# A change to a kernel

A Trainium2 kernel in raw Bass. Each change is traced through the code before it is run; then its result is given, and at the end why.

## The inputs

From the reference program:

~~~python
D_MODEL = 1024
BATCH = 1
SEQ = 1024
DEPTH = 1
DEC_BATCH = 8
DEC_SEQ = 8
PAST_LEN = 1024
PAGE_SIZE = 128
DIL_GROUPS = ((128, 1), (512, 4), (2048, 16))
N_GROUPS = 3
N_SLOTS = 8
HEAD_DIM = 64
ATT_W = N_GROUPS * N_SLOTS * HEAD_DIM
ATT_OUT = N_SLOTS * HEAD_DIM
ROPE_THETA = 10000.0
BAND_BLOCK = 128
D_CONV = D_MODEL
CONV_WIDTH = 3
PEER_HEADS = 8
PEER_N_KEYS = 128
PEER_N_EXPERTS = PEER_N_KEYS * PEER_N_KEYS
PEER_D_KEY = 256
PEER_TOPK = 16
PEER_CHUNK = 128
LN_EPS = 1e-5
DEEPNORM_ALPHA = (2.0 * DEPTH) ** 0.25
DEEPNORM_BETA = (8.0 * DEPTH) ** -0.25
N_IN = 3 * ATT_W + 3 * D_CONV + 2 * D_MODEL
NEG_INF = -1e30
kernel_name = "dilated_conv_peer_hybrid_step"
~~~

The reference program's inputs, by name, type and shape:

~~~text
x_prompt: float32 [1, 1024, 1024]
x_sample: float32 [8, 8, 1024]
cache_kv_w128: float32 [1, 8, 128, 2, 8, 64]
cache_kv_w512: float32 [1, 8, 512, 2, 8, 64]
cache_kv_w2048: float32 [1, 8, 1024, 2, 8, 64]
state_conv: float32 [1, 8, 2, 1024]
w_in: float32 [1, 1024, 9728]
conv_w: float32 [1, 3, 1024]
w_branch_attn: float32 [1, 512, 1024]
w_branch_conv: float32 [1, 1024, 1024]
w_out: float32 [1, 1024, 1024]
ln1_g: float32 [1, 1024]
ln1_b: float32 [1, 1024]
peer_w_q: float32 [1, 1024, 2048]
peer_keys_1: float32 [1, 128, 128]
peer_keys_2: float32 [1, 128, 128]
peer_u: float32 [1, 16384, 1024]
peer_v: float32 [1, 16384, 1024]
ln2_g: float32 [1, 1024]
ln2_b: float32 [1, 1024]
~~~

## The kernel

This version passes the check below. Parts that the changes do not touch are left out, as marked.

~~~python
import math
from contextlib import ExitStack
import numpy as np
import concourse.bass as bass
from concourse import mybir
from concourse.alu_op_type import AluOpType as ALU
ACT = mybir.ActivationFunctionType
F32 = mybir.dt.float32
F32R = mybir.dt.float32r
BF16 = mybir.dt.bfloat16
U32 = mybir.dt.uint32
AX = mybir.AxisListType
P = 128
D = 1024
KD = D // P
SEQ = 1024
DB, DS = 8, 8
NS = DB * DS
T = SEQ + NS
NT = (T + P - 1) // P
PT = SEQ // P
SLOTS, HD, NG = 8, 64, 3
AW = SLOTS * HD
ATT_W = NG * AW
SP = SLOTS // 2
GROUPS = ((128, 1), (512, 4), (2048, 16))
PREV = (128, 512, 1024)
CHUNKS = ((0, 384), (384, 384), (768, 320))
ALPHA = 2.0 ** 0.25
EPS = 1e-5
SCALE = HD ** -0.5
HEADS, KEYS, TOPK = 8, 128, 16
# ... lines 33 to 38 stand in the diff
    pe.matmul(out, lh, rh, start=first, stop=False)
    pe.matmul(out, lh, rl, start=False, stop=False)
    return pe.matmul(out, ll, rh, start=False, stop=last)
# ... lines 42 to 44 left out
        ps = c.enter_context(nc.psum_tensor("x_ps", [P, 2, D], F32))
# ... lines 46 to 87 left out
def prompt_attn(nc, io, k):
# ... lines 89 to 104 left out
    with ExitStack() as c:
        def sb(n, s, d=F32):
            return c.enter_context(nc.sbuf_tensor(n, s, d))
        def sem(n):
            return nc.alloc_semaphore(n)
# ... lines 110 to 114 left out
        tmp = sb("rope_tmp", [P, 2, W3])
# ... lines 116 to 120 left out
        with nc.sbuf_tensor("w_parts_k", [P, 2, KD, W3], F32R) as w2:
# ... lines 122 to 124 left out
        ps = c.enter_context(nc.psum_tensor("a_ps", [P, 8, 512], F32))
# ... lines 126 to 140 left out
        o_ready = sem("o_ready")
# ... lines 142 to 327 left out
                def turn(r, t):
                    src = qR[:, t % 2] if r == 0 else kR[:, t]
                    pe.wait_ge(rot_done, s * (2 * NT) + (r * NT + t + 1))
                    pe.wait_ge(turn_free, s * (2 * PT) + (r * PT + t + 1))
                    for g in range(NG):
                        m = pe.transpose(ps[:, 4 + t % 2, g * P:(g + 1) * P], src[:, g * P:(g + 1) * P], k["ident"][:])
                    m.then_inc(turned, 1)
# ... lines 335 to 399 left out
def sample_attn(nc, io, k):
    CT = 9
    NEW = NG * DS
# ... lines 403 to 406 left out
        def sb(n, s, d=F32):
            return c.enter_context(nc.sbuf_tensor(n, s, d))
        def sem(n):
            return nc.alloc_semaphore(n)
        C = sb("cache", [P, 2, CT, 2 * AW])
        new = sb("new", [NEW, 2, 3, AW])
# ... lines 413 to 422 left out
        ps = c.enter_context(nc.psum_tensor("b_ps", [P, 8, 512], F32))
# ... lines 424 to 438 left out
        rows = [x[0].rearrange("b r w s e -> b r (w s e)") for x in caches]
# ... lines 440 to 601 left out
            def step(b, x, more):
                scores(b, x)
                if more:
                    turn(b + 1, 1 - x)
                weigh_values(b, x, more)
# ... lines 607 to 609 left out
def conv_gates(nc, io, k):
    UNITS = (0, 2, 1, 3, 4)
    NU, NC = len(UNITS), len(CHUNKS)
    NST = 2 * DB
    CS = NST + 3
    AJ, DJ = 3 * NC, 2 * NC
    with ExitStack() as c:
        def sb(n, s, d=F32):
            return c.enter_context(nc.sbuf_tensor(n, s, d))
        def sem(n):
            return nc.alloc_semaphore(n)
        raw = sb("c_raw", [P, 2, KD, P])
        wh, wl = sb("c_wh", [P, 2, KD, P], F32R), sb("c_wl", [P, 2, KD, P], F32R)
        rows, cs, csj = sb("cs_rows", [CS, D]), sb("cs", [P, KD, CS]), sb("csj", [P, CS])
        ci, z = sb("ci", [P, T]), sb("z", [P, T])
        up, us = sb("u_prompt", [P, 2 + SEQ]), sb("u_sample", [P, DB, 2 + DS])
        gate = sb("gate", [P, 2, T])
        ulast, urows = sb("ulast", [P, KD, 2 + NST]), sb("urows", [2 + NST, D])
        ps = c.enter_context(nc.psum_tensor("c_ps", [P, 8, 512], F32))
# ... lines 629 to 769 left out
def branches(nc, io, k):
    KW = SP + KD
    NC = len(CHUNKS)
    with ExitStack() as c:
        def sb(n, s, d=F32):
            return c.enter_context(nc.sbuf_tensor(n, s, d))
        def sem(n):
            return nc.alloc_semaphore(n)
        raw = sb("r_raw", [P, KW, P])
        wh, wl = sb("r_wh", [P, 2, KW, P], F32R), sb("r_wl", [P, 2, KW, P], F32R)
        gate = sb("r_gate", [P, 2, 2, T])
# ... lines 781 to 783 left out
        ps = c.enter_context(nc.psum_tensor("r_ps", [P, 8, 512], F32))
# ... lines 785 to 788 left out
        gate_in = [sem(f"r_gate_in{x}") for x in range(2)]
# ... lines 790 to 862 left out
        def _(pe):
            pe.sem_inc(br_ready, 2 * NC)
            pe.wait_ge(att_lo, SP)
            with pe.Fori(0, KD // 2) as q:
                for x in range(2):
                    j = q * 2 + x
                    pe.wait_ge(w_lo, j + 2)
                    for y, (a, w) in enumerate(CHUNKS):
                        pe.wait_ge(br_done, j * NC + (y + 1 + NC))
                        for kk in range(SP):
                            split3(pe, ps[:, y, :w], wh[:, x, kk], wl[:, x, kk], atth[:, kk, a:a + w],
                                   attl[:, kk, a:a + w], kk == 0, kk == SP - 1)
                        for kk in range(KD):
                            o = split3(pe, ps[:, NC + y, :w], wh[:, x, SP + kk], wl[:, x, SP + kk],
# ... lines 877 to 888 stand in the diff
            return c.enter_context(nc.sbuf_tensor(f"{name}_{n}", s, F32))
        def sem(n):
            return nc.alloc_semaphore(f"{name}_{n}")
        self.gain_src, self.bias_src = gain, bias
        self.res, self.y = sb("res", [P, 2, D]), sb("y", [P, 2, D])
# ... lines 894 to 900 left out
    def load(self, sp):
        sp.dma_start(self.gain[:], self.gain_src.to_broadcast([P, D])).then_inc(self.consts, 16)
# ... lines 903 to 906 left out
    def stats(self, dve, x, n, update):
        y = self.y[:n, x]
        dve.scalar_tensor_tensor(out=y, in0=self.res[:n, x], scalar=ALPHA, in1=update, op0=ALU.mult,
                                 op1=ALU.add).then_inc(self.summed, 1)
        dve.drain()
        for a in range(2):
            dve.bn_stats(self.st[:n, x, 6 * a:6 * a + 6], y[:, 512 * a:512 * (a + 1)])
        dve.drain()
        dve.bn_aggr(self.mv[:n, x], self.st[:n, x]).then_inc(self.var_ready, 1)
# ... lines 916 to 929 left out
def mix_ln1(nc, io, k):
    WB = 4
    with ExitStack() as c:
        def sb(n, s, d=F32):
            return c.enter_context(nc.sbuf_tensor(n, s, d))
        def sem(n):
            return nc.alloc_semaphore(n)
        N = Norm(nc, c, "n1", io["ln1_g"], io["ln1_b"])
        wraw = sb("o_raw", [P, WB, D])
        wh, wl = sb("o_wh", [P, KD, D], F32R), sb("o_wl", [P, KD, D], F32R)
        raw = sb("m_raw", [P, 2, KD, P])
        mh, ml = sb("m_h", [P, 2, KD, P], F32R), sb("m_l", [P, 2, KD, P], F32R)
        ps = c.enter_context(nc.psum_tensor("m_ps", [P, 2, 2, D], F32))
# ... lines 943 to 947 left out
        h_turned, ht_hi, ht_lo = sem("h_turned"), sem("ht_hi"), sem("ht_lo")
# ... lines 949 to 960 left out
        def _(sp):
            def step(t, x, n):
# ... lines 963 to 966 left out
                if isinstance(t, int) and t == 0:
                    for kk in range(KD):
                        if kk >= WB:
                            sp.wait_ge(w_lo, kk - WB + 1)
                        sp.dma_start(wraw[:, kk % WB], io["w_out"][0, kk * P:(kk + 1) * P]).then_inc(wraw_in[kk % WB], 16)
# ... lines 972 to 974 left out
        def _(act):
            def split(t, x, n):
                act.wait_ge(tile_in[x], (t - x) * 16 + 32)
                act.wait_ge(y_ready, t + 1)
                act.activation(mh[:, x, :, :n], raw[:, x, :, :n], ACT.Copy).then_inc(m_hi, 1)
            split(0, 0, P)
            for kk in range(KD):
                act.wait_ge(wraw_in[kk % WB], 16 * (kk // WB + 1))
                act.activation(wh[:, kk], wraw[:, kk % WB], ACT.Copy).then_inc(w_hi, 1)
# ... lines 984 to 990 stand in the diff
                if not isinstance(t, int) or t:
                    turned(t - 1, 1 - x, P)
                N.root(act, t, x, n)
# ... lines 994 to 996 left out
        def _(dve):
            N.start(dve)
            dve.sem_inc(m_lo, 2)
            dve.sem_inc(ht_lo, 2)
            def split(t, x, n):
                dve.wait_ge(m_hi, t + 1)
                dve.tensor_tensor(ml[:, x, :, :n], raw[:, x, :, :n], mh[:, x, :, :n].bitcast(F32),
                                  ALU.subtract).then_inc(m_lo, 1)
            split(0, 0, P)
            for kk in range(KD):
                dve.wait_ge(w_hi, kk + 1)
# ... lines 1008 to 1016 stand in the diff
                    turned(t - 1, 1 - x, P)
                dve.wait_ge(h_stored, t + 1)
                dve.wait_ge(y_ready, t + 3)
                N.stats(dve, x, n, ps[:n, 0, x])
                N.scale(dve, t, x, n)
# ... lines 1022 to 1024 left out
        def _(pool):
            pool.sem_inc(h_stored, 2)
            pool.wait_ge(N.consts, 32)
            def step(t, x, n):
                N.affine(pool, t, x, n)
                pool.wait_ge(N.ready, t + 1)
                pool.dma_start(io["s_h"][bass.ds(t * P, n)], N.y[:n, x]).then_inc(h_out[x], 16)
                pool.wait_ge(h_out[x], (t - x) * 8 + 16)
                pool.sem_inc(h_stored, 1)
            over_tiles(pool, step)
        @block.tensor
        def _(pe):
            pe.sem_inc(y_ready, 2)
            def turn(t, x, n):
                pe.wait_ge(N.ready, t + 1)
                pe.wait_ge(ht_lo, t + 1)
                for j in range(KD):
                    m = pe.transpose(ps[:, 1, x, j * P:j * P + n], N.y[:n, x, j * P:(j + 1) * P], k["ident"][:n, :n])
                m.then_inc(h_turned, 1)
            def step(t, x, n):
                pe.wait_ge(m_lo, t + 3)
                pe.wait_ge(N.summed, t + 1)
                for a in range(2):
                    for kk in range(KD):
                        if isinstance(t, int) and t == a == 0:
                            pe.wait_ge(w_lo, kk + 1)
# ... lines 1051 to 1054 left out
                if not isinstance(t, int) or t:
                    turn(t - 1, 1 - x, P)
            over_tiles(pe, step)
# ... lines 1058 to 1064 stand in the diff
            return c.enter_context(nc.sbuf_tensor(n, s, d))
        def sem(n):
            return nc.alloc_semaphore(n)
        raw = sb("q_raw", [P, 2, KD, P])
        wh, wl = sb("q_wh", [P, 2, KD, P], F32R), sb("q_wl", [P, 2, KD, P], F32R)
# ... lines 1070 to 1082 left out
        first = sb("row_first", [P, NT, K])
# ... lines 1084 to 1086 left out
        sel = k["sel"]
        ps = c.enter_context(nc.psum_tensor("q_ps", [P, 8, 512], F32))
# ... lines 1089 to 1126 left out
        def _(act):
# ... lines 1128 to 1130 left out
            act.activation(kh[:], ps[:, 7, :2 * P].rearrange("p (x n) -> p x n", x=2), ACT.Copy).then_inc(keys_hi, 1)
            def split_w(h, x):
                act.wait_ge(raw_in[x], (h + 1) * 16)
# ... lines 1134 to 1140 stand in the diff
                        act.activation(qf[:, a:a + w], ps[:, y, :w], ACT.Copy)
                        act.activation(qh[:, x, a:a + w], ps[:, y, :w], ACT.Copy).then_inc(q_hi, 1)
                    if more:
                        split_w(h + 1, x)
            def scores(h, p):
                act.wait_ge(topped, h + 1)
                for x in range(2):
                    act.wait_ge(s_ready, h * 2 + (x + 3))
                    act.activation(s1[:, p, x, :PT], ps[:, 3:5].rearrange("p b (t n) -> p (b t) n", n=P), ACT.Copy)
                    act.activation(s1[:NS, p, x, PT], ps[:NS, 5, :P], ACT.Copy).then_inc(s_copied, 1)
# ... lines 1151 to 1165 left out
        def _(pool):
# ... lines 1167 to 1169 left out
            def split_w(h, x):
                pool.wait_ge(w_hi, h * 2 + (x + 1))
# ... lines 1172 to 1178 stand in the diff
                    if more:
                        split_w(h + 1, x)
            def look_up(h, p):
                pool.wait_ge(pos_ready, h + 1)
                pool.wait_ge(hot_free, h + 1)
                for x in range(2):
                    pool.tensor_tensor(hot[:, x], hlf[:, p, x].unsqueeze(3).to_broadcast([P, NT, K, K]),
                                       count[:].unsqueeze(1).unsqueeze(1).to_broadcast([P, NT, K, K]),
                                       ALU.subtract).then_inc(dist_ready, 1)
# ... lines 1188 to 1269 left out
        def _(pe):
# ... lines 1271 to 1273 left out
            for x in range(2):
                m = pe.transpose(ps[:, 7, x * P:(x + 1) * P], keys[:, x], k["ident"][:])
            m.then_inc(keys_turned, 1)
            pe.wait_ge(keys_lo, 1)
# ... lines 1278 to 1288 stand in the diff
                    pe.wait_ge(s_copied, h * 2 + (x + 1))
                    for t in range(NT):
                        n = rows_of(t)
                        m = split3(pe, ps[:n, 3 + t // 4, (t % 4) * P:(t % 4 + 1) * P], qh[:, x, t * P:t * P + n],
                                   ql[:, x, t * P:t * P + n], kh[:, x], kl[:, x], True, True)
                    m.then_inc(s_ready, 1)
# ... lines 1295 to 1301 stand in the diff
        def sb(n, s, d=F32):
            return c.enter_context(nc.sbuf_tensor(n, s, d))
# ... lines 1304 to 1310 stand in the diff
        ps = c.enter_context(nc.psum_tensor("g_ps", [P, 8, 512], F32))
        count_in, t_ready, t_done = sem("count_in"), sem("sel_turned"), sem("sel_copied")
# ... lines 1313 to 1324 left out
        def _(sp):
            sp.dma_start(count[:], io["c_count"]).then_inc(count_in, 16)
            sp.sem_inc(blk_free, 2)
            def step(b, x):
                sp.wait_ge(g_done, b * NGR + (NGR + RB))
                sp.dma_start(io["s_g"][b].rearrange("p i t -> p (i t)"), blk[:, x].rearrange("p i t -> p (i t)")).then_inc(blk_out[x], 16)
                sp.wait_ge(blk_out[x], (b - x) * 8 + 16)
                sp.sem_inc(blk_free, 1)
            over_blocks(sp, step)
# ... lines 1334 to 1343 stand in the diff
                    if g == 0:
                        act.wait_ge(blk_free, b + 1)
                    act.wait_ge(g_ready, b * NGR + (g + 1 + RB))
                    act.activation(blk[:, x, :, g * GT:(g + 1) * GT].rearrange("p i t -> p t i"),
                                   ps[:, g % RB].rearrange("p (t i) -> p t i", t=GT), ACT.Copy).then_inc(g_done, 1)
# ... lines 1349 to 1356 stand in the diff
                    dve.tensor_tensor(hot[:, g % RB], count[:].unsqueeze(1).unsqueeze(1).to_broadcast([P, 2, GT, P]),
                                      selT[:, 0:2, bass.ds(b * GB + g * GT, GT)].unsqueeze(3).to_broadcast([P, 2, GT, P]),
                                      ALU.is_equal).then_inc(hot_ready, 1)
# ... lines 1360 to 1366 stand in the diff
                    pool.tensor_tensor(hot[:, g % RB, 1], hot[:, g % RB, 1],
                                       selT[:, 2, bass.ds(b * GB + g * GT, GT)].unsqueeze(2).to_broadcast([P, GT, P]),
                                       ALU.mult).then_inc(hot_weighed, 1)
# ... lines 1370 to 1381 stand in the diff
                for g in range(NGR):
                    pe.wait_ge(hot_weighed, b * NGR + (g + 1))
                    pe.wait_ge(g_done, b * NGR + (g + 1))
                    for y in range(GT):
                        m = pe.matmul(ps[:, g % RB, y * P:(y + 1) * P], hot[:, g % RB, 0, y], hot[:, g % RB, 1, y],
                                      start=True, stop=True)
                    m.then_inc(g_ready, 1)
# ... lines 1389 to 1397 stand in the diff
        def sem(n):
            return nc.alloc_semaphore(n)
# ... lines 1400 to 1409 stand in the diff
        v_in = [sem(f"v_in{x}") for x in range(2)]
        gate_in = [sem(f"xg_in{x}") for x in range(2)]
        u_turned = sem("u_turned")
        u_hi, u_lo = sem("u_hi"), sem("u_lo")
        a_ready = sem("a_ready")
        gelu_done = sem("gelu_done")
        c_done = sem("c_done")
# ... lines 1417 to 1578 stand in the diff
        f_ready = sem("f_ready")
        y_out = [sem(f"y_out{x}") for x in range(2)]
        y_stored = sem("y_stored")
        block = c.enter_context(nc.Block())
# ... lines 1583 to 1598 stand in the diff
        def _(dve):
# ... lines 1600 to 1608 stand in the diff
        def _(pool):
            pool.sem_inc(y_stored, 2)
            pool.wait_ge(N.consts, 32)
            def step(t, x, n):
                N.affine(pool, t, x, n)
                pool.wait_ge(N.ready, t + 1)
# ... lines 1615 to 1633 stand in the diff
    scratch("s_qkv", (3, NG, DB, DS, AW))
    scratch("s_att", (SP, P, T))
# ... lines 1636 to 1642 stand in the diff
        done = 0
        def phase(f, *more):
            nonlocal done
            done += 1
            if done <= phases:
                f(nc, io, k, *more)
        mixer_sems = nc.snapshot_sems()
        with ExitStack() as mixer:
# ... lines 1651 to 1655 left out
            with ExitStack() as conv:
                for n in ("cvh", "cvl"):
                    k[n] = conv.enter_context(nc.sbuf_tensor(n, [P, KD, T], F32R))
# ... lines 1659 to 1674 stand in the diff
            @block.scalar
# ... lines 1676 to 1685 left out
def shape_constants():
# ... lines 1687 to 1707 left out
    new = [visible(t - np.arange(DS)[None, :], g) for g in range(NG)]
# ... lines 1709 to 1720 left out
    arrays, io = {}, {}
# ... lines 1722 to 1724 left out
        io[name] = nc.dram_tensor(f"in_{name}_dram", a.shape, _mybir.dt.from_np(a.dtype), kind="ExternalInput").ap()
    for name, a in shape_constants().items():
        arrays[f"in_{name}_dram"] = a
        io[name] = nc.dram_tensor(f"in_{name}_dram", a.shape, _mybir.dt.from_np(a.dtype), kind="ExternalInput").ap()
    for name, shape in _OUTS:
        io[name] = nc.dram_tensor(f"out_{name}_dram", shape, _mybir.dt.float32, kind="ExternalOutput").ap()
# ... lines 1731 to 1733 left out
~~~

## The check

Each version is built for the chip and then run in the instruction-level simulator with its race detector on. The run must end, and the outputs must be finite and agree with the reference within bounds. A version can fail by a data race, a semaphore race, a deadlock, NaN or inf, wrong values, a read of memory that it has not written, or a refusal by the build. The simulator fills memory that was never written with NaN and refuses most reads of bytes that still belong to an earlier tile. The race detector takes semaphore waits and drains, with what follows from them, as order. Queue order serves between TensorE's matmuls and transposes, except in the row-tile case below; on another engine it does not order a compute instruction's write after an earlier compute instruction's read, whatever the distance. It also counts as data races, when nothing orders them, two engines on one PSUM bank and 32-partition quadrant, reads included; two matmuls from different row tiles of one tiling mode into one bank and quadrant; and two Pool instructions in which different Q7 cores both read or both write the same 16 partitions, the cores being counted from each operand's start partition. A wait on an engine's compute instruction covers its earlier compute instructions. Most reads of SBUF or PSUM bytes last written under another tensor's name are refused, padding included.

## Change 1, to the kernel above

~~~diff
--- before.py
+++ after.py
@@ -33,6 +33,14 @@
 NEG = -1e30
 LOW = -3.0e38
 C_CONV = 3 * ATT_W
+GTILES = 4
+TA = GTILES * P
+TB = T - TA
+HCHUNKS = ((0, TA), (TA, TB // 2), (TA + TB // 2, TB // 2))
+def h_cols(k, which, kk, a, n):
+    if a < TA:
+        return k["hA" + which][:, kk, a:a + n]
+    return k["hB" + which][:, kk, a - TA:a - TA + n]
 def rows_of(t):
     return min(P, T - P * t)
 def split3(pe, out, lh, ll, rh, rl, first, last):
@@ -877,12 +885,8 @@
                                        k["cvh"][:, kk, a:a + w], k["cvl"][:, kk, a:a + w], kk == 0, kk == KD - 1)
                         o.then_inc(br_ready, 1)
 def over_tiles(eng, step):
-    step(0, 0, P)
-    with eng.Fori(0, (NT - 3) // 2) as q:
-        step(q * 2 + 1, 1, P)
-        step(q * 2 + 2, 0, P)
-    step(NT - 2, (NT - 2) % 2, P)
-    step(NT - 1, (NT - 1) % 2, NS)
+    for t in range(NT):
+        step(t, t % 2, rows_of(t))
 class Norm:
     def __init__(self, nc, c, name, gain, bias):
         def sb(n, s):
@@ -984,7 +988,7 @@
             act.wait_ge(N.eps_ready, 1)
             def turned(t, x, n):
                 act.wait_ge(h_turned, t + 1)
-                act.activation(k["hTh"][:, :, bass.ds(t * P, n)],
+                act.activation(h_cols(k, "h", slice(None), t * P, n),
                                ps[:, 1, x].rearrange("p (j n) -> p j n", j=KD)[:, :, :n], ACT.Copy).then_inc(ht_hi, 1)
             def step(t, x, n):
                 split_next(split, t, x)
@@ -1008,9 +1012,9 @@
                 dve.tensor_tensor(wl[:, kk], wraw[:, kk % WB], wh[:, kk].bitcast(F32), ALU.subtract).then_inc(w_lo, 1)
             def turned(t, x, n):
                 dve.wait_ge(ht_hi, t + 1)
-                at = bass.ds(t * P, n)
-                dve.tensor_tensor(k["hTl"][:, :, at], ps[:, 1, x].rearrange("p (j n) -> p j n", j=KD)[:, :, :n],
-                                  k["hTh"][:, :, at].bitcast(F32), ALU.subtract).then_inc(ht_lo, 1)
+                dve.tensor_tensor(h_cols(k, "l", slice(None), t * P, n),
+                                  ps[:, 1, x].rearrange("p (j n) -> p j n", j=KD)[:, :, :n],
+                                  h_cols(k, "h", slice(None), t * P, n).bitcast(F32), ALU.subtract).then_inc(ht_lo, 1)
             def step(t, x, n):
                 split_next(split, t, x)
                 if not isinstance(t, int) or t:
@@ -1058,7 +1062,7 @@
             turn(NT - 1, (NT - 1) % 2, NS)
 def retrieve(nc, io, k):
     K = TOPK
-    NC = len(CHUNKS)
+    NC = len(HCHUNKS)
     NU = 2 * HEADS
     with ExitStack() as c:
         def sb(n, s, d=F32):
@@ -1134,7 +1138,7 @@
                 act.activation(wh[:, x], raw[:, x], ACT.Copy).then_inc(w_hi, 1)
             def queries(h, more=True):
                 for x in range(2):
-                    for y, (a, w) in enumerate(CHUNKS):
+                    for y, (a, w) in enumerate(HCHUNKS):
                         act.wait_ge(q_ready, h * (2 * NC) + (x * NC + y + 1 + 2 * NC))
                         act.wait_ge(s_ready, h * 2 + (x + 1))
                         act.wait_ge(q_lo, h * (2 * NC) + (x * NC + y + 1))
@@ -1172,7 +1176,7 @@
                 pool.tensor_tensor(wl[:, x], raw[:, x], wh[:, x].bitcast(F32), ALU.subtract).then_inc(w_lo, 1)
             def queries(h, more=True):
                 for x in range(2):
-                    for y, (a, w) in enumerate(CHUNKS):
+                    for y, (a, w) in enumerate(HCHUNKS):
                         pool.wait_ge(q_hi, h * (2 * NC) + (x * NC + y + 1 + NC))
                         pool.tensor_tensor(ql[:, x, a:a + w], qf[:, a:a + w], qh[:, x, a:a + w].bitcast(F32),
                                            ALU.subtract).then_inc(q_lo, 1)
@@ -1278,11 +1282,11 @@
             with pe.Fori(0, HEADS) as h:
                 for x in range(2):
                     pe.wait_ge(w_lo, h * 2 + (x + 3))
-                    for y, (a, w) in enumerate(CHUNKS):
+                    for y, (a, w) in enumerate(HCHUNKS):
                         pe.wait_ge(q_hi, h * (2 * NC) + (x * NC + y + 1))
                         for kk in range(KD):
-                            m = split3(pe, ps[:, y, :w], wh[:, x, kk], wl[:, x, kk], k["hTh"][:, kk, a:a + w],
-                                       k["hTl"][:, kk, a:a + w], kk == 0, kk == KD - 1)
+                            m = split3(pe, ps[:, y, :w], wh[:, x, kk], wl[:, x, kk], h_cols(k, "h", kk, a, w),
+                                       h_cols(k, "l", kk, a, w), kk == 0, kk == KD - 1)
                         m.then_inc(q_ready, 1)
                 for x in range(2):
                     pe.wait_ge(q_lo, h * (2 * NC) + ((x + 2) * NC))
@@ -1295,7 +1299,9 @@
 GB = 64
 GT = 4
 def build_gates(nc, io, k):
-    NB = T // GB
+    NB = TB // GB
+    TILES = range(GTILES, NT)
+    NTB = len(TILES)
     NGR = GB // GT
     RB = 4
     with ExitStack() as c:
@@ -1304,7 +1310,8 @@
         def sem(n):
             return nc.alloc_semaphore(n)
         sel = k["sel"]
-        selT = sb("selT", [P, 3, T])
+        selT = sb("selT", [P, 3, TB])
+        eidf = sb("eid_f", [P, GTILES, P])
         count = sb("count", [P, P])
         hot = sb("hot", [P, RB, 2, GT, P])
         blk = sb("gate_block", [P, 2, P, GB])
@@ -1334,10 +1341,10 @@
         @block.scalar
         def _(act):
             act.sem_inc(g_done, RB)
-            for t in range(NT):
+            for y, t in enumerate(TILES):
                 n = rows_of(t)
-                act.wait_ge(t_ready, t + 1)
-                act.activation(selT[:, :, t * P:t * P + n], ps[:, 4 + t % 2, :3 * P].rearrange("p (w n) -> p w n", w=3)[:, :, :n],
+                act.wait_ge(t_ready, y + 1)
+                act.activation(selT[:, :, y * P:y * P + n], ps[:, 4 + y % 2, :3 * P].rearrange("p (w n) -> p w n", w=3)[:, :, :n],
                                ACT.Copy).then_inc(t_done, 1)
             def step(b, x):
                 for g in range(NGR):
@@ -1349,8 +1356,13 @@
             over_blocks(act, step)
         @block.vector
         def _(dve):
+            dve.scalar_tensor_tensor(out=eidf[:], in0=sel[:, 0, :GTILES], scalar=float(KEYS), in1=sel[:, 1, :GTILES],
+                                     op0=ALU.mult, op1=ALU.add)
+            dve.tensor_copy(k["gsel"][:], sel[:, 2, :GTILES])
+            dve.drain()
+            dve.tensor_copy(k["eid"][:], eidf[:])
             dve.wait_ge(count_in, 16)
-            dve.wait_ge(t_done, NT)
+            dve.wait_ge(t_done, NTB)
             def step(b, x):
                 for g in range(NGR):
                     dve.wait_ge(g_ready, b * NGR + (g + 1))
@@ -1360,7 +1372,7 @@
             over_blocks(dve, step)
         @block.gpsimd
         def _(pool):
-            pool.wait_ge(t_done, NT)
+            pool.wait_ge(t_done, NTB)
             def step(b, x):
                 for g in range(NGR):
                     pool.wait_ge(hot_ready, b * NGR + (g + 1))
@@ -1370,12 +1382,12 @@
             over_blocks(pool, step)
         @block.tensor
         def _(pe):
-            for t in range(NT):
+            for y, t in enumerate(TILES):
                 n = rows_of(t)
-                if t >= 2:
-                    pe.wait_ge(t_done, t - 1)
+                if y >= 2:
+                    pe.wait_ge(t_done, y - 1)
                 for w in range(3):
-                    m = pe.transpose(ps[:, 4 + t % 2, w * P:w * P + n], sel[:n, w, t], k["ident"][:n, :n])
+                    m = pe.transpose(ps[:, 4 + y % 2, w * P:w * P + n], sel[:n, w, t], k["ident"][:n, :n])
                 m.then_inc(t_ready, 1)
             pe.sem_inc(g_ready, RB)
             def step(b, x):
@@ -1389,9 +1401,12 @@
             over_blocks(pe, step)
 def experts(nc, io, k):
     NPAIR = KEYS // 2
-    NB = T // GB
-    NC = len(CHUNKS)
-    HD2 = KD // 2
+    NB = TB // GB
+    CW = TB // 2
+    HB = 8
+    NHB = GTILES * P // HB
+    TAIL = 2
+    RING = 6
     with ExitStack() as c:
         def sb(n, s, d=F32):
             return c.enter_context(nc.sbuf_tensor(n, s, d))
@@ -1400,10 +1415,15 @@
         uraw, vraw = sb("u_raw", [P, 2, D]), sb("v_raw", [P, 2, D])
         uh, ul = sb("u_h", [P, KD, P], F32R), sb("u_l", [P, KD, P], F32R)
         vh, vl = sb("v_h", [P, 2, D], F32R), sb("v_l", [P, 2, D], F32R)
-        ch, cl = sb("coef_h", [P, 4, T], F32R), sb("coef_l", [P, 4, T], F32R)
+        ch, cl = sb("coef_h", [P, 4, TB], F32R), sb("coef_l", [P, 4, TB], F32R)
         gate = sb("x_gate", [P, 2, NB, 2, GB])
-        tmp = sb("x_tmp", [P, 2, T])
+        tmp = sb("x_tmp", [P, 2, TB])
         acc = k["acc"]
+        urow, vrow = sb("u_row", [P, RING, D]), sb("v_row", [P, RING, D])
+        hrow, frow = sb("h_row", [P, 2, D]), sb("f_row", [P, 2, D])
+        dots, gelud, coef = sb("dots", [P, 2, HB]), sb("gelud", [P, 2, HB]), sb("g_coef", [P, 2, HB])
+        eid = k["eid"][:].rearrange("p t c -> p (t c)")
+        gsel = k["gsel"][:].rearrange("p t c -> p (t c)")
         ps = c.enter_context(nc.psum_tensor("e_ps", [P, 8, 512], F32))
         psT = ps[:, 0:2].rearrange("p b n -> p (b n)")
         u_in = [sem(f"u_in{x}") for x in range(2)]
@@ -1417,162 +1437,261 @@
         v_hi, v_lo = sem("v_hi"), sem("v_lo")
         o_ready = sem("xo_ready")
         o_added = sem("o_added")
+        urow_in = [sem(f"urow_in{x}") for x in range(RING)]
+        vrow_in = [sem(f"vrow_in{x}") for x in range(RING)]
+        hrow_in = [sem(f"hrow_in{x}") for x in range(2)]
+        dotted, weighed = sem("dotted"), sem("weighed")
+        row_gelu, row_coef = sem("row_gelu"), sem("row_coef")
+        f_out = [sem(f"f_out{x}") for x in range(2)]
         block = c.enter_context(nc.Block())
         u_view = io["peer_u"][0].rearrange("(p i) d -> i p d", i=KEYS)
         v_view = io["peer_v"][0].rearrange("(p i) d -> i p d", i=KEYS)
         g_view = io["s_g"].rearrange("b p (i w) t -> i p b (w t)", w=2)
-        def over_pairs(eng, step):
-            step(0, 0, False)
-            with eng.Fori(0, (NPAIR - 2) // 2) as q:
-                step(q * 2 + 1, 1, True)
-                step(q * 2 + 2, 0, True)
-            step(NPAIR - 1, 1, True)
+        def spans_of(p):
+            return (2 * p, 2 * p + 1) if p < TAIL else (p + TAIL,)
         @block.sync
         def _(sp):
-            def step(p, x, values):
+            def load_h(t):
+                if t >= 2:
+                    sp.wait_ge(dotted, P * (t - 1))
+                sp.dma_start(hrow[:, t % 2], io["s_h"][t * P:(t + 1) * P]).then_inc(hrow_in[t % 2], 16)
+            def store_f(t):
+                sp.wait_ge(weighed, P * (t + 1))
+                sp.dma_start(io["s_f"][t * P:(t + 1) * P], frow[:, t % 2]).then_inc(f_out[t % 2], 16)
+            load_h(0)
+            load_h(1)
+            for p in range(NPAIR):
                 for w in range(2):
-                    sp.wait_ge(u_turned, p * 2 + (w + 1))
-                    sp.dma_start(uraw[:, w], u_view[p * 2 + w]).then_inc(u_in[w], 16)
-                sp.wait_ge(c_done, p * 2 + 2)
-                sp.dma_start(gate[:, x].rearrange("p b w t -> p b (w t)"), g_view[p]).then_inc(gate_in[x], 16)
+                    e = 2 * p + w
+                    if e >= 2:
+                        sp.wait_ge(u_turned, e - 1)
+                    sp.dma_start(uraw[:, w], u_view[e]).then_inc(u_in[w], 16)
+                if p >= 2:
+                    sp.wait_ge(c_done, 2 * (p - 1))
+                sp.dma_start(gate[:, p % 2].rearrange("p b w t -> p b (w t)"), g_view[p]).then_inc(gate_in[p % 2], 16)
                 for w in range(2):
-                    sp.wait_ge(v_lo, p * 2 + (w + 1))
-                    sp.dma_start(vraw[:, w], v_view[p * 2 + w]).then_inc(v_in[w], 16)
-            over_pairs(sp, step)
+                    if p >= 1:
+                        sp.wait_ge(v_lo, 2 * (p - 1) + w + 1)
+                    sp.dma_start(vraw[:, w], v_view[2 * p + w]).then_inc(v_in[w], 16)
+                t, at = divmod(p, NPAIR // GTILES)
+                if at == 4 and 1 <= t < GTILES - 1:
+                    load_h(t + 1)
+                if at == 4 and t >= 1:
+                    store_f(t - 1)
+            store_f(GTILES - 1)
+            for x in range(2):
+                sp.wait_ge(f_out[x], 16 * (GTILES // 2))
         @block.scalar
         def _(act):
-            act.sem_inc(gelu_done, NC)
             def split_u(e):
-                act.wait_ge(u_turned, e + 3)
-                act.wait_ge(a_ready, e * NC + NC)
+                act.wait_ge(u_turned, e + 1)
+                if e >= 1:
+                    act.wait_ge(a_ready, e)
                 act.activation(uh[:], psT.rearrange("p (k n) -> p k n", k=KD), ACT.Copy).then_inc(u_hi, 1)
-            def gelu(e, w):
-                for y, (a, n) in enumerate(CHUNKS):
-                    act.wait_ge(a_ready, e * NC + (y + 1 + NC))
-                    if y == 0:
-                        act.wait_ge(c_done, e + 3)
-                    act.activation(tmp[:, w, a:a + n], ps[:, 2 + y, :n], ACT.Gelu).then_inc(gelu_done, 1)
+            def gelu(e):
+                act.wait_ge(a_ready, e + 1)
+                if e >= 2:
+                    act.wait_ge(c_done, e - 1)
+                act.activation(tmp[:, e % 2].rearrange("p (y n) -> p y n", y=2), ps[:, 2:4, :CW],
+                               ACT.Gelu).then_inc(gelu_done, 1)
             def split_v(p):
-                act.wait_ge(o_ready, (p + 1) * (KD * NC))
+                if p >= 1:
+                    act.wait_ge(o_ready, KD * p)
                 for w in range(2):
-                    act.wait_ge(v_in[w], (p + 1) * 16)
+                    act.wait_ge(v_in[w], 16 * (p + 1))
                     act.activation(vh[:, w], vraw[:, w], ACT.Copy).then_inc(v_hi, 1)
-            def step(p, x, values):
-                for w in range(2):
-                    if w == 0 and values:
-                        split_v(p - 1)
-                    gelu(p * 2 + w, w)
-                    if not (isinstance(p, int) and p * 2 + w == KEYS - 1):
-                        split_u(p * 2 + w + 1)
+            def gelu_rows(s):
+                act.wait_ge(dotted, HB * (s + 1))
+                if s >= 2:
+                    act.wait_ge(row_coef, s - 1)
+                act.activation(gelud[:, s % 2], dots[:, s % 2], ACT.Gelu).then_inc(row_gelu, 1)
             split_u(0)
-            over_pairs(act, step)
+            for p in range(NPAIR):
+                if p >= 1:
+                    split_v(p - 1)
+                gelu(2 * p)
+                split_u(2 * p + 1)
+                for s in (spans_of(p - 1) if p >= TAIL else ()):
+                    if TAIL < s < NHB:
+                        gelu_rows(s)
+                if p < TAIL:
+                    for s in spans_of(p):
+                        gelu_rows(s)
+                gelu(2 * p + 1)
+                if p < NPAIR - 1:
+                    split_u(2 * p + 2)
             split_v(NPAIR - 1)
         @block.gpsimd
         def _(pool):
-            pool.sem_inc(c_done, 4)
-            def step(p, x, values):
+            def coefs(e):
+                p, w = divmod(e, 2)
+                s = 2 * (p % 2) + w
+                if w == 0:
+                    pool.wait_ge(gate_in[p % 2], 16 * (p // 2 + 1))
+                pool.wait_ge(gelu_done, e + 1)
+                if p >= 2:
+                    pool.wait_ge(o_ready, KD * (p - 1))
+                t3 = tmp[:, w].rearrange("p (b t) -> p b t", t=GB)
+                pool.tensor_tensor(t3, t3, gate[:, p % 2, :, w], ALU.mult)
+                pool.drain()
+                pool.tensor_copy(ch[:, s], tmp[:, w])
+                pool.drain()
+                pool.tensor_tensor(cl[:, s], tmp[:, w], ch[:, s].bitcast(F32), ALU.subtract).then_inc(c_done, 1)
+            def fetch_u(r):
+                if r >= RING:
+                    pool.wait_ge(dotted, r - RING + 1)
+                pool.indirect_dma_start(urow[:, r % RING], None, io["peer_u"][0],
+                                        bass.IndirectOffsetOnAxis(ap=eid[:, r:r + 1], axis=0)).then_inc(urow_in[r % RING], 16)
+            def fetch_v(r):
+                if r >= RING:
+                    pool.wait_ge(weighed, r - RING + 1)
+                pool.indirect_dma_start(vrow[:, r % RING], None, io["peer_v"][0],
+                                        bass.IndirectOffsetOnAxis(ap=eid[:, r:r + 1], axis=0)).then_inc(vrow_in[r % RING], 16)
+            def fetch(s, half):
+                for x in range(half * HB // 2, (half + 1) * HB // 2):
+                    if s < NHB:
+                        fetch_u(s * HB + x)
+                    if s >= TAIL:
+                        fetch_v((s - TAIL) * HB + x)
+            for p in range(NPAIR):
+                *first, last = spans_of(p)
+                for s in first:
+                    fetch(s, 0)
+                    fetch(s, 1)
                 for w in range(2):
-                    e, s = p * 2 + w, 2 * x + w
-                    if w == 0:
-                        pool.wait_ge(gate_in[x], (p - x) * 8 + 16)
-                    pool.wait_ge(gelu_done, e * NC + 2 * NC)
-                    if values:
-                        pool.wait_ge(o_ready, p * (KD * NC))
-                    t3 = tmp[:, w].rearrange("p (b t) -> p b t", t=GB)
-                    pool.tensor_tensor(t3, t3, gate[:, x, :, w], ALU.mult)
-                    pool.drain()
-                    pool.tensor_copy(ch[:, s], tmp[:, w])
-                    pool.drain()
-                    pool.tensor_tensor(cl[:, s], tmp[:, w], ch[:, s].bitcast(F32), ALU.subtract).then_inc(c_done, 1)
-            over_pairs(pool, step)
+                    fetch(last, w)
+                    coefs(2 * p + w)
         @block.vector
         def _(dve):
-            dve.memset(acc[:], 0.0)
-            dve.sem_inc(u_lo, 1)
-            dve.sem_inc(v_lo, 2)
-            dve.sem_inc(o_added, NC)
             def split_u(e):
                 dve.wait_ge(u_hi, e + 1)
                 dve.tensor_tensor(ul[:], psT.rearrange("p (k n) -> p k n", k=KD), uh[:].bitcast(F32),
                                   ALU.subtract).then_inc(u_lo, 1)
-            def split_v(p):
-                for w in range(2):
-                    dve.wait_ge(v_hi, p * 2 + (w + 1))
-                    dve.tensor_tensor(vl[:, w], vraw[:, w], vh[:, w].bitcast(F32), ALU.subtract).then_inc(v_lo, 1)
-            def add(p, ds):
-                for d in ds:
-                    for y, (a, n) in enumerate(CHUNKS):
-                        dve.wait_ge(o_ready, p * (KD * NC) + (d * NC + y + 1 + KD * NC))
-                        dve.tensor_tensor(acc[:, d, a:a + n], ps[:, 5 + y, :n], acc[:, d, a:a + n],
-                                          ALU.add).then_inc(o_added, 1)
-            def step(p, x, values):
-                for w in range(2):
-                    d = w * HD2
-                    if w == 0 and values:
-                        split_v(p - 1)
-                    if values:
-                        add(p - 1, [d])
-                    if not (isinstance(p, int) and p * 2 + w == KEYS - 1):
-                        split_u(p * 2 + w + 1)
-                    if values:
-                        add(p - 1, [d + 1])
-                    if values:
-                        add(p - 1, [d + 2, d + 3])
+            def split_v(p, w):
+                dve.wait_ge(v_hi, 2 * p + w + 1)
+                dve.tensor_tensor(vl[:, w], vraw[:, w], vh[:, w].bitcast(F32), ALU.subtract).then_inc(v_lo, 1)
+            def add(p, d):
+                out = acc[:, d].rearrange("p (y n) -> p y n", y=2)
+                new = ps[:, 4 + 2 * (d % 2):6 + 2 * (d % 2), :CW]
+                dve.wait_ge(o_ready, KD * p + d + 1)
+                if p == 0:
+                    dve.tensor_copy(out, new).then_inc(o_added, 1)
+                else:
+                    dve.tensor_tensor(out, new, out, ALU.add).then_inc(o_added, 1)
+            def dot(s, x):
+                r, t = s * HB + x, s * HB // P
+                if r % P == 0:
+                    dve.wait_ge(hrow_in[t % 2], 16 * (t // 2 + 1))
+                if x == 0 and s >= 2:
+                    dve.wait_ge(row_gelu, s - 1)
+                dve.wait_ge(urow_in[r % RING], 16 * (r // RING + 1))
+                dve.tensor_tensor_reduce(urow[:, r % RING], urow[:, r % RING], hrow[:, t % 2], 1.0, 0.0, ALU.mult, ALU.add,
+                                         dots[:, s % 2, x:x + 1]).then_inc(dotted, 1)
+            def weigh(s, x):
+                r, t = s * HB + x, s * HB // P
+                f = frow[:, t % 2]
+                dve.wait_ge(vrow_in[r % RING], 16 * (r // RING + 1))
+                if r % P == 0:
+                    if t >= 2:
+                        dve.wait_ge(f_out[t % 2], 16 * (t // 2))
+                    dve.tensor_scalar(f, vrow[:, r % RING], coef[:, s % 2, x:x + 1], None, ALU.mult).then_inc(weighed, 1)
+                else:
+                    dve.scalar_tensor_tensor(out=f, in0=vrow[:, r % RING], scalar=coef[:, s % 2, x:x + 1], in1=f,
+                                             op0=ALU.mult, op1=ALU.add).then_inc(weighed, 1)
+            def weights(s):
+                dve.wait_ge(row_gelu, s + 1)
+                dve.tensor_tensor(coef[:, s % 2], gelud[:, s % 2], gsel[:, s * HB:(s + 1) * HB],
+                                  ALU.mult).then_inc(row_coef, 1)
+            def rows(s, a, b):
+                for x in range(a, b):
+                    if s < NHB:
+                        dot(s, x)
+                    if s >= TAIL:
+                        dve.drain()
+                        weigh(s - TAIL, x)
+                if b == HB and 1 <= s <= NHB:
+                    weights(s - 1)
             split_u(0)
-            over_pairs(dve, step)
-            split_v(NPAIR - 1)
-            add(NPAIR - 1, range(KD))
+            for p in range(NPAIR):
+                *first, last = spans_of(p)
+                for s in first:
+                    rows(s, 0, HB)
+                if p >= 1:
+                    split_v(p - 1, 0)
+                    split_v(p - 1, 1)
+                rows(last, 0, 1)
+                if p >= 1:
+                    add(p - 1, 0)
+                split_u(2 * p + 1)
+                for d in (1, 2, 3):
+                    if p >= 1:
+                        add(p - 1, d)
+                    if d > 1:
+                        rows(last, d - 1, d)
+                rows(last, 3, 6)
+                if p >= 1:
+                    add(p - 1, 4)
+                if p < NPAIR - 1:
+                    split_u(2 * p + 2)
+                for d in (5, 6, 7):
+                    if p >= 1:
+                        add(p - 1, d)
+                    if d > 5:
+                        rows(last, d, d + 1)
+            for w in range(2):
+                split_v(NPAIR - 1, w)
+            for d in range(KD):
+                add(NPAIR - 1, d)
         @block.tensor
         def _(pe):
-            pe.sem_inc(u_turned, 2)
-            pe.sem_inc(a_ready, NC)
-            pe.sem_inc(o_ready, KD * NC)
-            def turn(e, w, p):
-                pe.wait_ge(u_in[w], (p + 1) * 16)
-                pe.wait_ge(u_lo, e + 1)
+            def turn(e):
+                pe.wait_ge(u_in[e % 2], 16 * (e // 2 + 1))
+                if e >= 1:
+                    pe.wait_ge(u_lo, e)
                 for j in range(KD):
-                    m = pe.transpose(psT[:, j * P:(j + 1) * P], uraw[:, w, j * P:(j + 1) * P], k["ident"][:])
+                    m = pe.transpose(psT[:, j * P:(j + 1) * P], uraw[:, e % 2, j * P:(j + 1) * P], k["ident"][:])
                 m.then_inc(u_turned, 1)
             def activations(e):
-                pe.wait_ge(u_lo, e + 2)
-                for y, (a, n) in enumerate(CHUNKS):
-                    pe.wait_ge(gelu_done, e * NC + (y + 1))
+                pe.wait_ge(u_lo, e + 1)
+                if e >= 1:
+                    pe.wait_ge(gelu_done, e)
+                for y in range(2):
                     for kk in range(KD):
-                        m = split3(pe, ps[:, 2 + y, :n], uh[:, kk], ul[:, kk], k["hTh"][:, kk, a:a + n],
-                                   k["hTl"][:, kk, a:a + n], kk == 0, kk == KD - 1)
-                    m.then_inc(a_ready, 1)
-            def values(p, x, half):
+                        m = split3(pe, ps[:, 2 + y, :CW], uh[:, kk], ul[:, kk], k["hBh"][:, kk, y * CW:(y + 1) * CW],
+                                   k["hBl"][:, kk, y * CW:(y + 1) * CW], kk == 0, kk == KD - 1)
+                m.then_inc(a_ready, 1)
+            def values(p, half):
                 if half == 0:
-                    pe.wait_ge(v_lo, p * 2 + 4)
-                    pe.wait_ge(c_done, p * 2 + 6)
-                for d in range(half * HD2, (half + 1) * HD2):
-                    for y, (a, n) in enumerate(CHUNKS):
-                        pe.wait_ge(o_added, p * (KD * NC) + (d * NC + y + 1))
+                    pe.wait_ge(v_lo, 2 * p + 2)
+                    pe.wait_ge(c_done, 2 * p + 2)
+                for d in range(half * KD // 2, (half + 1) * KD // 2):
+                    if p * KD + d >= 2:
+                        pe.wait_ge(o_added, p * KD + d - 1)
+                    for y in range(2):
                         for w in range(2):
-                            s = 2 * x + w
-                            m = split3(pe, ps[:, 5 + y, :n], vh[:, w, d * P:(d + 1) * P], vl[:, w, d * P:(d + 1) * P],
-                                       ch[:, s, a:a + n], cl[:, s, a:a + n], w == 0, w == 1)
-                        m.then_inc(o_ready, 1)
-            turn(0, 0, 0)
-            def step(p, x, vals):
+                            s = 2 * (p % 2) + w
+                            m = split3(pe, ps[:, 4 + 2 * (d % 2) + y, :CW], vh[:, w, d * P:(d + 1) * P],
+                                       vl[:, w, d * P:(d + 1) * P], ch[:, s, y * CW:(y + 1) * CW],
+                                       cl[:, s, y * CW:(y + 1) * CW], w == 0, w == 1)
+                    m.then_inc(o_ready, 1)
+            turn(0)
+            for p in range(NPAIR):
                 for w in range(2):
-                    e = p * 2 + w
+                    e = 2 * p + w
                     activations(e)
-                    if w == 0:
-                        turn(e + 1, 1, p)
-                    elif not (isinstance(p, int) and p == NPAIR - 1):
-                        turn(e + 1, 0, p + 1)
-                    if vals:
-                        values(p - 1, 1 - x, w)
-            over_pairs(pe, step)
-            values(NPAIR - 1, 1, 0)
-            values(NPAIR - 1, 1, 1)
+                    if e < KEYS - 1:
+                        turn(e + 1)
+                    if p >= 1:
+                        values(p - 1, w)
+            values(NPAIR - 1, 0)
+            values(NPAIR - 1, 1)
 def ln2_out(nc, io, k):
     with ExitStack() as c:
         def sem(n):
             return nc.alloc_semaphore(n)
         N = Norm(nc, c, "n2", io["ln2_g"], io["ln2_b"])
         stage = c.enter_context(nc.sbuf_tensor("f_stage", [P, 2, KD, P], F32))
+        frow = c.enter_context(nc.sbuf_tensor("f_in_row", [P, 2, D], F32))
         ps = c.enter_context(nc.psum_tensor("f_ps", [P, 2, D], F32))
         h_in = [sem(f"h_in{x}") for x in range(2)]
         staged = sem("staged")
@@ -1583,16 +1702,22 @@
         @block.sync
         def _(sp):
             N.load(sp)
-            def step(t, x, n):
+            for t in range(NT):
+                x, n = t % 2, rows_of(t)
                 sp.wait_ge(N.summed, t + 1)
-                sp.dma_start(N.res[:n, x], io["s_h"][bass.ds(t * P, n)]).then_inc(h_in[x], 16)
-            over_tiles(sp, step)
+                sp.dma_start(N.res[:n, x], io["s_h"][t * P:t * P + n]).then_inc(h_in[x], 16)
+                if t < GTILES:
+                    sp.dma_start(frow[:n, x], io["s_f"][t * P:t * P + n]).then_inc(h_in[x], 16)
+        def loaded(t):
+            return sum(2 if u < GTILES else 1 for u in range(t % 2, t + 1, 2))
         @block.scalar
         def _(act):
             act.wait_ge(N.eps_ready, 1)
             def step(t, x, n):
-                act.wait_ge(f_ready, t + 1)
-                act.activation(stage[:, x, :, :n], k["acc"][:, :, bass.ds(t * P, n)], ACT.Copy).then_inc(staged, 1)
+                if t >= GTILES:
+                    if t >= GTILES + 2:
+                        act.wait_ge(f_ready, t - GTILES - 1)
+                    act.activation(stage[:, x, :, :n], k["acc"][:, :, t * P - TA:t * P - TA + n], ACT.Copy).then_inc(staged, 1)
                 N.root(act, t, x, n)
             over_tiles(act, step)
         @block.vector
@@ -1600,9 +1725,10 @@
             N.start(dve)
             def step(t, x, n):
                 dve.wait_ge(y_stored, t + 1)
-                dve.wait_ge(h_in[x], (t - x) * 8 + 16)
-                dve.wait_ge(f_ready, t + 3)
-                N.stats(dve, x, n, ps[:n, x])
+                dve.wait_ge(h_in[x], 16 * loaded(t))
+                if t >= GTILES:
+                    dve.wait_ge(f_ready, t - GTILES + 1)
+                N.stats(dve, x, n, ps[:n, x] if t >= GTILES else frow[:n, x])
                 N.scale(dve, t, x, n)
             over_tiles(dve, step)
         @block.gpsimd
@@ -1615,19 +1741,18 @@
                 dst = io["o_y_prompt"][0].rearrange("(t p) d -> t p d", p=P)[t] if n == P else \
                     io["o_y_sample"].rearrange("b s d -> (b s) d")
                 pool.dma_start(dst, N.y[:n, x]).then_inc(y_out[x], 16)
-                pool.wait_ge(y_out[x], (t - x) * 8 + 16)
+                pool.wait_ge(y_out[x], 16 * (t // 2 + 1))
                 pool.sem_inc(y_stored, 1)
             over_tiles(pool, step)
         @block.tensor
         def _(pe):
-            pe.sem_inc(f_ready, 2)
-            def step(t, x, n):
-                pe.wait_ge(staged, t + 1)
+            for t in range(GTILES, NT):
+                x, n = t % 2, rows_of(t)
+                pe.wait_ge(staged, t - GTILES + 1)
                 pe.wait_ge(N.summed, t + 1)
                 for j in range(KD):
                     m = pe.transpose(ps[:n, x, j * P:(j + 1) * P], stage[:, x, j, :n], k["ident"][:])
                 m.then_inc(f_ready, 1)
-            over_tiles(pe, step)
 def program(nc, io, phases=99):
     def scratch(name, shape):
         io[name] = nc.dram_tensor(name, shape, F32).ap()
@@ -1636,7 +1761,8 @@
     scratch("s_gate", (2, KD, P, T))
     scratch("s_merged", (KD, P, T))
     scratch("s_h", (T, D))
-    scratch("s_g", ((T + GB - 1) // GB, P, KEYS, GB))
+    scratch("s_g", (TB // GB, P, KEYS, GB))
+    scratch("s_f", (TA, D))
     with ExitStack() as c:
         k = {"ident": c.enter_context(nc.sbuf_tensor("ident", [P, P], F32)),
              "cache_moved": c.enter_context(nc.semaphore("cache_moved"))}
@@ -1659,16 +1785,20 @@
                 phase(conv_gates)
                 phase(branches)
         with ExitStack() as peer:
-            for n in ("hTh", "hTl"):
-                k[n] = peer.enter_context(nc.sbuf_tensor(n, [P, KD, T], F32R))
-            phase(mix_ln1)
-            nc.clear_and_free_semaphores(nc.allocated_since(mixer_sems))
-            nc.all_engine_barrier()
+            for n in ("hBh", "hBl"):
+                k[n] = peer.enter_context(nc.sbuf_tensor(n, [P, KD, TB], F32R))
+            k["eid"] = peer.enter_context(nc.sbuf_tensor("eid", [P, GTILES, P], U32))
+            k["gsel"] = peer.enter_context(nc.sbuf_tensor("gsel", [P, GTILES, P], F32))
             with ExitStack() as ret:
+                for n in ("hAh", "hAl"):
+                    k[n] = ret.enter_context(nc.sbuf_tensor(n, [P, KD, TA], F32R))
+                phase(mix_ln1)
+                nc.clear_and_free_semaphores(nc.allocated_since(mixer_sems))
+                nc.all_engine_barrier()
                 k["sel"] = ret.enter_context(nc.sbuf_tensor("sel", [P, 3, NT, P], F32))
                 phase(retrieve)
                 phase(build_gates)
-            k["acc"] = peer.enter_context(nc.sbuf_tensor("acc", [P, KD, T], F32))
+            k["acc"] = peer.enter_context(nc.sbuf_tensor("acc", [P, KD, TB], F32))
             phase(experts)
             phase(ln2_out)
         with nc.Block() as block:
~~~

### Trace

1. Inventory of the diff, in order.
   - Helpers: `GTILES`=4, `TA`=512, `TB`=576, `HCHUNKS`=(0,512),(512,288),(800,288), and `h_cols`.
   - `over_tiles`: unrolled over t=0..8.
   - `mix_ln1`: writes hA/hB halves instead of `hTh`/`hTl`.
   - `retrieve`: chunk list changed, still three chunks, in banks 0 to 2.
   - `build_gates`: selT covers tiles 4..8, NB=9, and `eid` and `gsel` are new.
   - `experts`: dense path for 576 columns, gathered rows for 512 tokens, rings of 6, and new semaphores `dotted`, `weighed`, `row_gelu`, `row_coef`, `f_out`.
   - `ln2_out`: reads `s_f` for tiles 0..3.
   - `program`: new scopes and scratch `s_f`.

2. Can a tile straddle hA and hB? Tile 3 is columns 384..511 and tile 4 starts at 512, which maps to hB column 0. Chunks split at 512 as well, and a 512-column fp32 output fills exactly one 2 KiB bank. No straddle exists.

3. Space.
   - `mix_ln1`: hA 32768, hB 36864, `eid` and `gsel` 4096, local buffers 131072, `ident` 512. That is 205312 bytes plus small statistics, against about 212992, so over 7 KiB remains.
   - `experts`: 59904 outside and 138944 inside, 198848 in all.
   - `retrieve` grows by 4 KiB, and its total cannot be formed from the printed lines.

4. `build_gates`. Transposes wait `t_done` at y-1 for y>=2, which frees bank 4+y%2. The last selT write ends at 4*128+64=576. `eid` = sel0*128+sel1 matches `u_view` "(p i) d", where the partition is sel0. A drain stands between `eidf` and its copy. The body of `over_blocks` is left out; NB goes from 17 to 9, both odd.

5. Experts, dense semaphores.
   - `turn(e)` waits `u_lo` at e, so DVE and (before it, through `u_hi`) ACT have finished with banks 0 and 1.
   - `activations(e)` waits `u_lo` at e+1 and `gelu_done` at e, freeing banks 2 and 3.
   - `values` waits `o_added` at p*KD+d-1, which frees bank pair 4+2*(d%2) after the add two groups back.
   - `ch` slots reopen at `o_ready` KD*(p-1).
   - `acc` is written by the p==0 copies over 2*288=576 columns before any read.

6. Row buffers. `fetch_u(r)` waits `dotted` r-5 and `fetch_v(r)` waits `weighed` r-5, matching six slots. Each `weigh` follows a `dve.drain()`, covering both the running sum in `frow` and the `coef` read. `load_h(2)` at p=20 wants 128 dots, which are complete by span 15 (p=13). `store_f(0)` wants weighed 128, reached in span 17 (p=15). SP does not block the rest.

7. Is the interleaving of ACT and DVE acyclic in the first trip? At p=0, `spans_of(0)` is (0,1), so DVE has first=[0] and last=1. DVE's order is:
   - `split_u(0)`, then `rows(0, 0, HB)`: `dotted` reaches 8.
   - `rows(last, 0, 1)`: 9.
   - `split_u(1)`, which waits `u_hi` 2.
   - d=2 and d=3 give `rows(1,1,2)` and `rows(1,2,3)`: 11.
   - `rows(last, 3, 6)`: 14.
   - `split_u(2)`, whose first line is `dve.wait_ge(u_hi, e + 1)`, so `u_hi` 3.
   - Only afterwards `rows(1,6,7)` and `rows(1,7,8)`: 15 and 16.

8. ACT's order at p=0:
   - `split_u(0)` brings `u_hi` to 1.
   - `gelu(0)`.
   - `split_u(1)` brings `u_hi` to 2.
   - Since p < TAIL, `for s in spans_of(p): gelu_rows(s)` runs s=0 and s=1.
   - `gelu_rows(0)` waits `dotted` 8, which is met.
   - `gelu_rows(1)` executes `act.wait_ge(dotted, HB * (s + 1))`, so `dotted` 16.
   - `gelu(1)` and `split_u(2)`, the third increment of `u_hi`, stand behind it.

9. Do the counts close a cycle? DVE stops at `split_u(2)` with `dotted`=14 and needs `u_hi`=3. ACT stops at `gelu_rows(1)` with `u_hi`=2 and needs `dotted`=16. `dotted` is incremented only by DVE's `dot`, and `u_hi` only by ACT's `split_u`. Neither has an initial `sem_inc`, and each engine executes its waits in stream order. The two dots that ACT needs are queued behind the DVE wait that only ACT can release.

10. Does anything stop DVE before that point, or rescue it?
   - Pool issues `fetch(0,0)`, `fetch(0,1)`, `fetch(1,0)`, then `coefs(0)` after `gelu_done` 1, which ACT's `gelu(0)` supplies. It then issues `fetch(1,1)`, rows 12..15, waiting `dotted` up to 10. Rows through 13 arrive.
   - PE runs `activations(0)`, `turn(1)`, `activations(1)` after `u_lo` 2 and `gelu_done` 1, then `turn(2)`, which SP's third u load feeds after `u_turned` 1.
   - Pool waits in `coefs(1)` for `gelu_done` 2, also behind the stuck ACT.
   - Nothing outside the pair posts the missing counts, so the block is timing-independent.

11. Other counts, had it run on. At p=2, ACT visits `spans_of(1)`=(2,3). The filter `TAIL < s < NHB` lets s=3 through, though p=1 already ran `gelu_rows(3)`. `row_gelu` would then run one ahead. That lies beyond the stop at p=0.

12. `ln2_out`, briefly. `loaded(t)` gives 2, 2, 4, 4, 5, 5, 6, 6, 7 and matches the DMA increments per parity. `f_ready` at t-3 matches one transpose group per tile from 4. It is never reached.

13. Weighing. The ACT/DVE cycle at p=0 is certain on every schedule and precedes the duplicated `gelu_rows(3)`. A build refusal remains only a small possibility, through the unprinted `retrieve` total or the signature of `tensor_tensor_reduce`. The forecast is a deadlock in `experts`, with DVE waiting for `u_hi` 3 and ACT for `dotted` 16.

Verdict before the run: it deadlocks (chance of passing: 2 in 100).

### Result

The version deadlocked.

~~~text
DeadlockException: Deadlock detected!
simulate(): machine quiescent with 14 timeline(s) still parked — deadlock:
  Core 0: DVE waits for ACT, ACT waits for DVE.
  The program has branches, so an instruction said to be still to come may never run.
  Core 0: DVE is stuck at I-17008 (TensorTensor, kernel.py:1568): u_hi (Sem140) is 2 and must be >= 3. ACT I-10668 (Activation, kernel.py:1490) would add 1, but comes 3 instructions after I-10663, where ACT is stuck; 125 more instructions would add to it.
  Core 0: ACT is stuck at I-10663 (Activation, kernel.py:1507): d
~~~

## Trying a fix

Step 9 found it: DVE's `u_hi` 2 against 3 is `split_u(2)`, I-17008; ACT, parked at I-10663, is `gelu_rows(1)`, whose message text is cut after "d". The repair moves a pair's last span behind the next `split_u`, which also removes step 11's second `gelu_rows(3)`.

~~~diff
--- before.py
+++ after.py
@@ -1512,9 +1512,7 @@
                 gelu(2 * p)
                 split_u(2 * p + 1)
-                for s in (spans_of(p - 1) if p >= TAIL else ()):
-                    if TAIL < s < NHB:
-                        gelu_rows(s)
-                if p < TAIL:
-                    for s in spans_of(p):
+                late = spans_of(p - 1)[-1:] if p >= 1 else ()
+                for s in late + spans_of(p)[:-1]:
+                    if s < NHB:
                         gelu_rows(s)
                 gelu(2 * p + 1)
~~~

ACT now runs spans 0; 1 and 2; 3; 4 and so on, each of the 64 once. At p=1, `gelu_rows(1)` precedes `weights(1)`, and `gelu_rows(2)` needs only dots queued before that wait. From p=2, `gelu_rows(p + 1)` waits on dots that ended in the previous trip. No buffer grows. The main risk is a fault beyond the stop, in the gathered rows' values or `ln2_out`; the printed counts there agree, so a pass is likely. Chance of passing: 85 in 100.

The patched version passed the check.

The run confirms that the new order of ACT's spans ends the deadlock and that the outputs agree; the patched version was not run on a chip. The patch cures the fault: each of the 64 spans now gets its gelu once, with its waits unchanged. It gives up no part of the change; at p=0 and p=1 the last span's gelu comes a trip later on ACT. Besides its dots, `gelu_rows(2)` waits for `row_coef` 1, which `weights(0)` posts at the end of DVE's trip p=0, so that wait closes no cycle either.

## Why change 1 failed

The deciding rule is that each engine runs its stream in order, so a wait also holds back every later post of that engine. The Trainium skill's "PSUM — Partial Sum Buffer" states strict FIFO queues for ScalarE and VectorE. Before the change, no wait of ACT in `experts` named a count that DVE posts, and the row work did not exist. A chip would hang too (not run).

The trace in hindsight. Steps 7 to 9 decided it and hold, and so does step 10's claim that nothing outside the pair rescues it. Step 11's repeated `gelu_rows(3)` at p=2 lay beyond the stop and was not reached in the failing version; the patched version gives span 3 once. Its pass also settles step 3's open space total in `retrieve` and step 13's doubt about `tensor_tensor_reduce`, since the patch touches neither. Step 4 left the body of `over_blocks` open because it is not printed.

To carry over. When two engines each wait on counts that the other posts, write both engines' streams for each kind of trip and count each semaphore at every wait. A batch that one engine finishes only after a wait on the other must not be awaited in that other's stream ahead of the post that ends the wait.
